# A change to a kernel

A Trainium2 kernel in raw Bass. Each change is traced through the code before it is run; then its result is given, and at the end why.

## The inputs

From the reference program:

~~~python
D_MODEL = 2048
BATCH = 1
SEQ = 256
DEPTH = 1
HEAD_DIM = 128
A_Q_HEADS = 8
A_KV_HEADS = 2
A_GROUP = A_Q_HEADS // A_KV_HEADS
A_HALF_WINDOW = 128
B_PATTERNS = ((128, 1), (512, 4), (2048, 16))
B_GROUPS = 3
B_HEADS_PER_GROUP = 4
B_HEADS = B_GROUPS * B_HEADS_PER_GROUP
B_HALF_SPAN = 64
N_BUCKETS = 32
MAX_DISTANCE = 1024
N_ATTN_HEADS = A_Q_HEADS + B_HEADS
PEER_HEADS = 8
PEER_NKEYS = 128
PEER_EXPERTS = PEER_NKEYS * PEER_NKEYS
PEER_QDIM = 256
PEER_TOPK = 16
PEER_TOKEN_BLOCK = 128
EPS = 1e-6
A_Q_W = A_Q_HEADS * HEAD_DIM
A_KV_W = A_KV_HEADS * HEAD_DIM
B_W = B_HEADS * HEAD_DIM
B_OUT_W = B_HEADS_PER_GROUP * HEAD_DIM
IN_WIDTH = A_Q_W + 2 * A_KV_W + 3 * B_W + 2 * D_MODEL
kernel_name = "hybrid_gated_swa_dilated_peer"
_drawn_inputs = setup_inputs
def setup_inputs(seed: int = 0) -> dict:
    key = jax.random.key(seed)
    ks = jax.random.split(key, 16)
    f32 = jnp.float32
    nrm = lambda k, shape, scale: jax.random.normal(k, shape, f32) * scale
    return {
        "x": nrm(ks[0], (BATCH, SEQ, D_MODEL), 1.0),
        "rel_bias": nrm(ks[1], (N_BUCKETS, N_ATTN_HEADS), 0.5),
        "norm_mix_g": 1.0 + nrm(ks[2], (DEPTH, D_MODEL), 0.01),
        "w_in": nrm(ks[3], (DEPTH, D_MODEL, IN_WIDTH), D_MODEL ** -0.5),
        "sink_a": nrm(ks[4], (DEPTH, A_Q_HEADS), 0.5),
        "w_oa": nrm(ks[5], (DEPTH, A_Q_W, D_MODEL), A_Q_W ** -0.5),
        "w_ob": nrm(ks[6], (DEPTH, B_OUT_W, D_MODEL), B_OUT_W ** -0.5),
        "w_out": nrm(ks[7], (DEPTH, D_MODEL, D_MODEL), D_MODEL ** -0.5),
        "norm_ffn_g": 1.0 + nrm(ks[8], (DEPTH, D_MODEL), 0.01),
        "peer_wq": nrm(ks[9], (DEPTH, D_MODEL, PEER_HEADS * PEER_QDIM), D_MODEL ** -0.5),
        "peer_keys": nrm(ks[10], (DEPTH, PEER_HEADS, 2, PEER_NKEYS, PEER_QDIM // 2), (PEER_QDIM // 2) ** -0.5),
        "peer_u": nrm(ks[11], (DEPTH, PEER_EXPERTS, D_MODEL), D_MODEL ** -0.5),
        "peer_v": nrm(ks[12], (DEPTH, PEER_EXPERTS, D_MODEL), PEER_HEADS ** -0.5),
        "norm_final_g": 1.0 + nrm(ks[13], (D_MODEL,), 0.01),
    }
def setup_inputs(seed=0):
    import zlib
    import numpy as np
    out = dict(_drawn_inputs(seed))
    spreads = {}
    factors = {'norm_mix_g': 6.396, 'sink_a': 8.0, 'norm_ffn_g': 22.984, 'norm_final_g': 30.776}
    for name, (base, spread) in spreads.items():
        noise = np.random.default_rng([zlib.crc32(name.encode()), seed]).standard_normal(out[name].shape)
        drawn = base * np.exp(spread * noise) if base else spread * noise
        out[name] = __import__('jax').numpy.asarray(drawn.astype(out[name].dtype))
    for name, factor in factors.items():
        out[name] = (out[name] * factor).astype(out[name].dtype)
    return out
~~~

## The kernel

This version passes the check below. Parts that the changes do not touch are left out, as marked.

~~~python
from contextlib import ExitStack
import numpy as np
import concourse.bass as bass
from concourse import mybir
F32 = mybir.dt.float32
F32R = mybir.dt.float32r
BF16 = mybir.dt.bfloat16
U32 = mybir.dt.uint32
ALU = mybir.AluOpType
ACT = mybir.ActivationFunctionType
AX = mybir.AxisListType
P = 128
T = 256
TT = T // P
D = 2048
KT = D // P
HD = 128
A_Q, A_KV = 8, 2
A_GROUP = A_Q // A_KV
B_G, B_S = 3, 4
B_H = B_G * B_S
HEADS = A_Q + B_H
# ... lines 23 to 25 left out
PH, NK, TOPK = 8, 128, 16
# ... lines 27 to 33 left out
N_QK, N_V, N_GATE = A_Q + B_H + A_KV + B_H, A_KV + B_H, 2 * KT
CHUNKS = {"qk": 2 * N_QK, "v": 2 * N_V, "gate": 2 * N_GATE, "o": KT + KT // 2,
          "out": 2 * KT, "pq": 2 * HC, "u": 2 * NK, "down": 2 * NK}
BLOCKS = {"qk": N_QK, "v": N_V, "gate": N_GATE, "o": KT, "out": KT, "pq": HC, "u": NK}
# ... lines 38 to 43 left out
UPPER0 = {"qk": 0, "out": BLOCK0["o"], "u": BLOCK0["o"] + KT}
N_BIAS = 384
N_DELTA = 512
# ... lines 47 to 64 left out
def head_kinds():
    kinds = np.zeros((1 + B_G, HEADS), np.float32)
# ... lines 67 to 73 left out
S = 32
TD = T - S
COPIES = P // S
PICKS = PH * TOPK // COPIES
STEPS = 2 * PICKS
PAIRS = TD // 2
# ... lines 80 to 101 left out
WEIGHED = (STEPS - (UG - UR) - 2 * (CHUNKS["u"] // BODY - UG) + 1) // 2
def dots_of(it, s):
# ... lines 104 to 106 left out
    return (n,) if s % 2 and n < STEPS else ()
def adds_of(c, half):
    first, apart = (2, 7 / 2) if half else ((WEIGHED + 2) * BODY, 11 / 4)
    return tuple(m for m in range(PICKS) if first + int(m * apart) == c)
# ... lines 111 to 123 left out
        self.eng, self.sem, self.base, self.n, self.it, self.per, self.first = eng, sem, 0, 0, None, 0, 0
    def loop(self, it, per, first=0):
        self.it, self.per, self.first, self.n = it, per, first, 0
# ... lines 127 to 129 left out
        self.it, self.n = None, 0
# ... lines 131 to 140 left out
def run(eng, body, name, *fs, steps=None, per=0, carried=(), carry=False, peel=1):
    count = CHUNKS[name] // BODY
    def late(it, s):
        for f, lag in fs:
            if s >= lag or not (isinstance(it, int) and it == 0):
                f(it, s - lag)
    def first(it, s):
        carried_out(carried, s)
        late(it, s)
    body(name, 0, first)
    for it in range(1, peel):
        body(name, it, late)
    if steps:
        steps.flat()
    if peel < count:
        with eng.Fori(peel, count) as it:
            if steps:
                steps.loop(it, per, peel)
            body(name, it, late)
        if steps:
            steps.end_loop(count - peel)
    left = [(f, lag, count) for f, lag in fs]
    if carry:
        return left
    for s in range(BODY):
        carried_out(left, s)
    if steps:
        steps.flat()
def carried_out(left, s):
    for f, lag, count in left:
        if s < lag:
            f(count, s - lag)
def build(nc, A, out):
    with ExitStack() as ctx:
# ... lines 175 to 181 left out
        ARENA = MOVE + 32 * KB
# ... lines 183 to 190 left out
        move_u = at("move_u", MOVE, [P, KT, 2 * TD], F32R)
# ... lines 192 to 204 left out
        g_ffn = small("g_ffn", [P, KT])
# ... lines 206 to 211 left out
        rstd_in = nc.alloc_sbuf_tensor_at("rstd_in", [P, T], F32, offset=one_at)
# ... lines 213 to 216 left out
        act_now = [at(f"act_now{i}", (one_at, MOVE + 16 * KB)[i // 2] + i % 2 * 2 * KB, [P, 2 * TD], F32R) for i in range(ACTS)]
        qk = at("qk", ARENA, [P, N_QK, T])
        v_nat = at("v_nat", ARENA + 34 * KB, [P, TT, N_V, HD])
        gates = at("gates", ARENA + 48 * KB, [P, 2 * KT, T])
        bias = at("bias", ARENA + 80 * KB, [P, HEADS, N_BIAS])
# ... lines 222 to 229 left out
        table_sb = at("table_sb", ARENA + 118 * KB, [N_ROWS, HEADS])
        line_sb = at("line_sb", ARENA + 110 * KB, [HEADS, N_DELTA])
        ssq = at("ssq", ARENA + 122 * KB, [P, T])
        mean = at("mean", ARENA + 123 * KB, [P, T])
        rstd = at("rstd", ARENA + 124 * KB, [P, T])
        work = at("work", ARENA + 125 * KB, [P, T])
# ... lines 236 to 238 left out
        x1 = at("x1", ARENA + 16 * KB, [P, KT, T])
        sq1 = [at(f"sq1{i}", ARENA + (108 + i) * KB, [P, T]) for i in range(2)]
        move2 = at("move2", ARENA + 48 * KB, [P, KT, 2 * T], F32R)
        xr = at("xr", ARENA, [P, KT, T])
# ... lines 243 to 265 left out
        act = at("act", ARENA, [P, NK, TD])
        hs4 = at("hs4", ARENA + 112 * KB, [P, KT, P])
# ... lines 268 to 272 left out
        idx = at("idx", MOVE + 31 * KB, [P, STEPS], U32)
        dots = at("dots", MOVE + 31 * KB + 256, [P, STEPS])
        gates_s = at("gates_s", MOVE + 31 * KB + 512, [P, PICKS])
        w_s = at("w_s", MOVE + 31 * KB + 640, [P, PICKS])
        fold = at("fold", MOVE + 31 * KB + 768, [P, S])
# ... lines 278 to 284 left out
        line_dram = nc.dram_tensor("line_scratch", [HEADS * N_DELTA], F32)
# ... lines 286 to 297 left out
        line_sum, line_ready, line_out = sem("line_sum"), sem("line_ready"), sem("line_out")
        rescaled = sem("rescaled")
        sq_ready, ssq_ready, ssq_sum = sem("sq_ready"), sem("ssq_ready"), sem("ssq_sum")
        inv_ready, root_ready = sem("inv_ready"), sem("root_ready")
# ... lines 302 to 305 left out
        rstd_done, rstd_turned, rstd_kept = sem("rstd_done"), sem("rstd_turned"), sem("rstd_kept")
        xr_ready, h2_hi, h2_ready = sem("xr_ready"), sem("h2_hi"), sem("h2_ready")
# ... lines 308 to 323 left out
        hs_ready, rows_turned, rows_kept, sel_in = sem("hs_ready"), sem("rows_turned"), sem("rows_kept"), sem("sel_in")
# ... lines 325 to 340 left out
        def _(sp):
            def load(name, it, s, first=False):
                c = CHUNK0[name] + BODY * it + s
                if not first:
                    sp.wait_ge(lo_ready, c - RAW + 1)
                src = A["w_" + name][bass.ds(BODY * it + s, 1), :, :].rearrange("a p n -> p (a n)")
                sp.dma_start(raw[s][:], src).then_inc(raw_landed[s], 16)
            def load_x(q):
                sp.dma_start(x_t[:, 4 * q:4 * q + 4, :], A["x_t"][:, 4 * q:4 * q + 4, :]).then_inc(x_in[q], 16)
            sp.dma_start(g_mix[:], A["g_mix"]).then_inc(g_in, 16)
            load_x(0)
            load("qk", 0, 0, first=True)
            load_x(1)
            load_x(2)
            load("qk", 0, 1, first=True)
            load_x(3)
            load("qk", 0, 2, first=True)
            load("qk", 0, 3, first=True)
            sp.dma_start(rows_sb[:], A["bias_rows"]).then_inc(small_in, 16)
            sp.dma_start(table_sb[0:N_BUCKETS, :], A["rel_bias"]).then_inc(small_in, 16)
            sp.dma_start(table_sb[N_BUCKETS:N_ROWS, :], A["head_kinds"]).then_inc(small_in, 16)
            sp.dma_start(ident[:], A["ident"]).then_inc(const_in, 16)
            sp.dma_start(g_ffn[:], A["g_ffn"]).then_inc(const_in, 16)
            sp.dma_start(sinks[:], spread(A["sink_a"], A_Q)).then_inc(const_in, 16)
# ... lines 365 to 372 stand in the diff
            for n in range(HEADS // SLANT):
                sp.dma_start(bias[:, n * SLANT:(n + 1) * SLANT, :], slant(line_dram, n * SLANT, SLANT)
                             ).then_inc(bias_in, 16)
                for s in range(BODY):
                    load("qk", n + 3, s)
            with sp.Fori(HEADS // SLANT + 3, CHUNKS["qk"] // BODY) as it:
                for s in range(BODY):
                    load("qk", it, s)
            for name in ("v", "gate"):
                with sp.Fori(0, CHUNKS[name] // BODY) as it:
                    for s in range(BODY):
                        load(name, it, s)
            with sp.Fori(0, 2) as it:
                for s in range(BODY):
                    load("o", it, s)
            sp.wait_ge(att_ready, 4)
            sp.dma_start(x_again[:], A["x_t"]).then_inc(x_again_in, 16)
            with sp.Fori(2, CHUNKS["o"] // BODY) as it:
                for s in range(BODY):
                    load("o", it, s)
            with sp.Fori(0, CHUNKS["out"] // BODY) as it:
# ... lines 394 to 397 left out
            sp.wait_ge(merged_lo, KT)
            sp.dma_start(keys_sb[:], A["keys"]).then_inc(keys_in, 16)
            for s in range(BODY):
                load("pq", 1, s)
            sp.wait_ge(x1_ready, KT)
            sp.dma_start(x1_dram.ap(), flat(x1[:])).then_inc(x1_out, 16)
            sp.dma_start(sel[:], A["sel"]).then_inc(sel_in, 16)
            sp.dma_start(fold[:], A["fold"]).then_inc(sel_in, 16)
            with sp.Fori(2, CHUNKS["pq"] // BODY) as it:
                for s in range(BODY):
                    load("pq", it, s)
            with sp.Fori(0, CHUNKS["u"] // BODY) as it:
# ... lines 410 to 414 left out
            sp.wait_ge(x1_out, 16)
            sp.wait_ge(move_free, 1)
            kept = x1_dram.ap().rearrange("p (k t) -> p k t", k=KT)
            with sp.Fori(2, 2 + KT // 2) as it:
                for s in range(BODY):
                    load("down", it, s)
                    if s == 1:
                        pair = bass.ds(it * 2 - 4, 2)
                        sp.dma_start(x2[:, pair, :], kept[:, pair, :]).then_inc(x2_in, 16)
            with sp.Fori(2 + KT // 2, CHUNKS["down"] // BODY) as it:
                for s in range(BODY):
                    load("down", it, s)
            for n in range(4):
                sp.wait_ge(y_dve, n + 1)
                part = slice(4 * n, 4 * n + 4)
                sp.dma_start(out[:, part, :], x2[:, part, :]).then_inc(y_out, 16)
            sp.wait_ge(y_out, 16 * 4)
        @block.gpsimd
        def _(pool):
            pool.wait_ge(rescaled, 1)
            pool.wait_ge(block_summed, BLOCK0["v"] + 2)
            with pool.Fori(0, A_Q) as h:
                pool.wait_ge(scores_done, h + 1)
                nc.gpsimd.tensor_copy(q_now[:, 0, :], pick1(qk, h)).then_inc(q_staged, 1)
            with pool.Fori(0, B_S) as s:
                pool.wait_ge(scores_done, s + A_Q + 1)
                heads = qk[:, A_Q:A_Q + B_H, :].rearrange("p (g s) t -> p g s t", s=B_S)
                nc.gpsimd.tensor_copy(q_now[:], heads[:, :, bass.ds(s, 1), :].rearrange("p g a t -> p g (a t)")
                                      ).then_inc(q_staged, 1)
                pool.wait_ge(vn_ready, N_V + 2)
                pool.wait_ge(pv_done, s + A_Q)
                for tt in range(TT):
                    vs = v_nat[:, tt, A_KV:, :].rearrange("p (g s) d -> p g s d", s=B_S)
                    nc.gpsimd.tensor_copy(v_now[:, tt, :, :], vs[:, :, bass.ds(s, 1), :].rearrange("p g a d -> p g (a d)")
                                          ).then_inc(v_staged, 1)
# ... lines 450 to 465 stand in the diff
                if table == "w_down":
                    pool.wait_ge(dot_done, min(STEPS, STEPS - 1 + n))
                    if n >= 2:
                        pool.wait_ge(row_added, n - 1)
                lines = A[table].rearrange("c p n -> (c p) n") if table == "w_down" else A[table]
                nc.gpsimd.indirect_dma_start(rows[n % 2][:], None, lines,
                                             bass.IndirectOffsetOnAxis(ap=idx[:, n:n + 1], axis=0)
                                             ).then_inc(row_landed[n % 2], 16)
            pool.wait_ge(idx_ready, 1)
            gather("u_rows", 0)
            gather("u_rows", 1)
            pool.wait_ge(found_turned, 3)
# ... lines 478 to 480 left out
            pool.wait_ge(experts_ready, 2)
            gather("u_rows", 2)
            for n in range(PAIRS):
                if n % BODY == 2:
                    gather("u_rows", n // BODY + 3)
                if n >= 2:
                    pool.wait_ge(gates_spread, n - 1)
                for t in (2 * n, 2 * n + 1):
                    ins = nc.gpsimd.tensor_scalar(one_j[n % 2][:, t % 2, :], iota128[:], j_t[:, t:t + 1], gate_t[:, t:t + 1],
                                                  ALU.is_equal, ALU.mult)
                ins.then_inc(one_j_ready, 1)
            pool.wait_ge(gates_spread, PAIRS)
# ... lines 493 to 506 stand in the diff
                slot = s % RAW
                a.wait_ge(raw_landed[slot], it * 16 + (cb // 4 + s // 4) * 16 + 16)
                a.wait_ge(chunk_used, it * BODY + cb + s + 1)
                nc.scalar.copy(hi[slot][:], raw[slot][:]).then_inc(hi_ready, 1)
            def upper_of(b, e, used, multiplied_to=None, w=T):
                a.wait_ge(chunk_used, used + RAW)
                if multiplied_to is not None:
                    a.wait_ge(multiplied, multiplied_to)
                a.wait_ge(block_summed, b + 1)
                nc.scalar.copy(upper[e][:, 0:w], ps[e][:, w:2 * w]).then_inc(upper_ready, 1)
            def body(name, it, after=None, used_by=None):
                c0, b0 = CHUNK0[name], BLOCK0[name]
                for s in range(BODY):
# ... lines 520 to 526 left out
                    elif s % 2:
                        upper_of(it * 2 + b0 + s // 2, s // 2, it * BODY + c0 + s + 1,
                                 it * 2 + s // 2 - J_KEPT + 1 if used_by else None, TD if name == "u" else T)
# ... lines 530 to 535 left out
            a.wait_ge(g_in, 16)
            for k in range(KT):
                if k % 4 == 0:
                    a.wait_ge(x_in[k // 4], 16)
                if k in (4, 8):
                    hi_of(0, 0, k // 4 - 1)
                nc.scalar.activation(move[:, k, 0:T], x_t[:, k, :], ACT.Copy, scale=g_mix[:, k:k + 1]).then_inc(x_hi, 1)
            def square_x(it, s):
                if s < 2:
                    for q in (2 * s, 2 * s + 1):
                        part = slice(4 * q, 4 * q + 4)
                        nc.scalar.activation(x_sq[:, part, :], x_t[:, part, :], ACT.Square).then_inc(sq_ready, 1)
            def line_and_root(it, s):
# ... lines 549 to 554 stand in the diff
            body("qk", 0, square_x)
            body("qk", 1, line_and_root)
            with a.Fori(2, CHUNKS["qk"] // BODY) as it:
                body("qk", it)
            def keep_v(it, s):
                if s % 2:
                    n, e = it * 2 + s // 2, s // 2 % 2
                    a.wait_ge(vt_turned, n + 3)
                    nc.scalar.copy(v_nat[:, :, bass.ds(n, 1), :].rearrange("p t a d -> p t (a d)"),
                                   ps[6 + e][:, 0:T].rearrange("p (t d) -> p t d", t=TT)).then_inc(vn_ready, 1)
            left = run(a, body, "v", (keep_v, 3), carry=True)
            def heads_a(h, s):
                if s == 0:
# ... lines 568 to 576 left out
                if s == 3:
                    a.wait_ge(pv_done, h + 1)
                    nc.scalar.copy(pick1(qk, h), ps[5][:, 0:T]).then_inc(o_ready, 1)
            body("gate", 0, lambda h, s: (carried_out(left, s), heads_a(h, s)))
            with a.Fori(1, A_Q) as h:
                body("gate", h, heads_a)
            def slot(s4, last=False):
                def heads_b(half):
                    def f(it, s):
                        if last and half == 1 and s < 3:
# ... lines 587 to 589 left out
                            nc.scalar.copy(att[:, lo_:hi_, 0:T], qk[:, lo_:hi_, :]).then_inc(att_hi, 1)
# ... lines 591 to 600 left out
                        if half == 1 and s == 3:
                            a.wait_ge(pv_done, s4 + A_Q + 1)
                            nc.scalar.copy(pick1(qk, s4 + A_Q), ps[5][:, 0:T]).then_inc(o_ready, 1)
# ... lines 604 to 611 left out
            nc.scalar.copy(att[:, A_Q + B_S - 1, 0:T], qk[:, A_Q + B_S - 1, :]).then_inc(att_hi, 1)
# ... lines 613 to 631 left out
            left = [(last_merged, 1, 0)]
            def keep_raw(it, s):
                if s % 2:
                    n = it * 2 + s // 2
                    a.wait_ge(x1_ready, n + 1)
                    nc.scalar.activation(move2[:, bass.ds(n, 1), 0:T].rearrange("p a t -> p (a t)"), pick1(x1, n), ACT.Copy,
                                         scale=g_ffn[:, bass.ds(n, 1)]).then_inc(raw_hi, 1)
            def square(it, s):
                if s % 2:
                    n = it * 2 + s // 2
                    a.wait_ge(sq_added, n + 1)
                    nc.scalar.activation(sq1[s // 2 % 2][:], pick1(x1, n), ACT.Square).then_inc(x1_sq, 1)
            a.wait_ge(const_in, 16 * 4)
            left = run(a, body, "out", (keep_raw, 1), (square, 1), carried=left, carry=True,
                       peel=CHUNKS["out"] // BODY)
            def root2(it, s):
                if it == 0 and s == 2:
                    nc.scalar.preload_act_table(ACT.Sqrt)
                if it == 1 and s == 0:
                    a.wait_ge(inv_ready, 2)
                    nc.scalar.activation(rstd[:], work[:], ACT.Sqrt).then_inc(root_ready, 1)
                if it == 2 and s == 2:
                    a.wait_ge(rstd_turned, 1)
                    nc.scalar.copy(rstd_tok[:], ps[5][:, 0:T].rearrange("p (t k) -> p t k", t=TT)[:, :, 0]).then_inc(rstd_kept, 1)
            def keep_h2(it, s):
                k = it * BODY + s - H2_0
# ... lines 658 to 663 stand in the diff
                    a.wait_ge(key_scores, n + 3)
                    a.wait_ge(top_ready, n + 1)
                    nc.scalar.copy(score[e][:], ps[6 + e][:, 0:T].rearrange("p (t k) -> p t k", t=TT)).then_inc(score_ready, 1)
            def keep_top(it, s):
                if s % 2:
                    n, e = it * 2 + s // 2, s // 2 % 2
                    a.wait_ge(top_ready, n + 3)
                    nc.scalar.copy(top_s[:].rearrange("p t h c k -> p t (h c) k")[:, :, bass.ds(n, 1), :]
                                   .rearrange("p t a k -> p t (a k)"), top_now[e][:])
                    nc.scalar.copy(top_i[:].rearrange("p t h c k -> p t (h c) k")[:, :, bass.ds(n, 1), :]
                                   .rearrange("p t a k -> p t (a k)"), idx_now[e][:]).then_inc(top_kept, 1)
            def keep_rows(it, s):
# ... lines 676 to 679 left out
            left = run(a, body, "pq", (root2, 0), (keep_h2, 0), (keep_scores, 3), (keep_rows, 3), (keep_top, 4),
                       carried=left, carry=True, peel=CHUNKS["pq"] // BODY)
            def gelu_of(j, e, dst):
                a.wait_ge(block_summed, j + BLOCK0["u"] + 3)
                nc.scalar.activation(dst, upper[e][:, 0:TD], ACT.Gelu).then_inc(act_ready, 1)
# ... lines 685 to 690 left out
            body("u", 0, lambda it, s: (carried_out(left, s), gelu_kept(it, s) if s else None))
            def exp_of(tt):
                a.wait_ge(best_ready, TT - tt)
                nc.scalar.activation(found_g[:, tt, :], found_g[:, tt, :], ACT.Exp, scale=rstd_tok[:, tt:tt + 1]
# ... lines 695 to 699 left out
            def gelu_and_index(it, s):
                gelu_kept(it, s)
                if s == 3:
                    a.wait_ge(e_turned, 1)
                    for q in range(COPIES):
                        own = slice(q * S, (q + 1) * S)
                        nc.scalar.copy(idx[own, :].rearrange("p (c m) -> p c m", c=2),
                                       ps[7][own, 0:2 * P].rearrange("p (c k) -> p c k", c=2)[:, :, own])
                        ins = nc.scalar.copy(gates_s[own, :], ps[7][own, 2 * P + q * S:2 * P + (q + 1) * S])
# ... lines 709 to 724 left out
            def gelu(it, s):
                if s == 0:
                    gelu_of(it * 2 - 1, 1, upper[1][:, 0:TD])
                if s == 2:
                    gelu_of(it * 2, 0, upper[0][:, 0:TD])
            def gelu_split(j, e):
                t = 2 * pairs_before(j)
                a.wait_ge(block_summed, j + BLOCK0["u"] + 3)
                if t < TD:
                    nc.scalar.activation(act[:, j, t:TD], upper[e][:, t:TD], ACT.Gelu)
# ... lines 735 to 750 left out
            def act_hi_of(it, s, j):
                nc.scalar.copy(act_now[s % ACTS][:, 0:TD], pick1(act, j)).then_inc(act_hi_ready, 1)
# ... lines 753 to 762 left out
            gelu_of(NK - 1, 1, upper[1][:, 0:TD])
            def down(it, half, last=False, after=None):
                for s in range(BODY):
                    if not (last and s >= 2):
                        hi_of(CHUNK0["down"], it, s + 2)
                        if isinstance(it, int) and it == 0 and s == 0:
# ... lines 769 to 783 left out
            def scale_tile(n):
                return nc.scalar.activation(x2[:, n, :], x2[:, n, :], ACT.Copy, scale=g_final[:, n:n + 1])
            def kept_tiles(it, s):
                n = it - HALF - 1
                if s == 3 and n < 2:
                    part = slice(4 * n, 4 * n + 4)
                    nc.scalar.activation(sq2[:, part, :], x2[:, part, :], ACT.Square).then_inc(x2_sq, 1)
# ... lines 791 to 816 left out
            for n in range(KT // 2, KT):
                a.wait_ge(x2_sq, n - KT // 2 + 3)
                scale_tile(n).then_inc(x2_scaled, 1)
                if n == KT - 2:
                    a.wait_ge(inv_ready, 3)
                    nc.scalar.activation(rstd2[:], work2[:], ACT.Sqrt).then_inc(root_ready, 1)
        @block.vector
        def _(v):
# ... lines 825 to 834 left out
            def normed_sum_of(b, bank, dst):
# ... lines 836 to 838 left out
                nc.vector.tensor_tensor(dst, upper[bank][:], rstd_in[:], ALU.mult).then_inc(block_summed, 1)
            def rsqrt_of(m, w, r, n):
                nc.vector.reciprocal(w, m).then_inc(inv_ready, 1)
                root_of(m, w, r, n)
            def root_of(m, w, r, n):
                v.wait_ge(root_ready, n)
                for o, x0, x1_ in ((w, r, r), (w, w, m)):
                    did(nc.vector.tensor_tensor(o, x0, x1_, ALU.mult))
                    wait()
                did(nc.vector.tensor_scalar(w, w, -0.5, 1.5, ALU.mult, ALU.add))
                wait()
                did(nc.vector.tensor_tensor(r, r, w, ALU.mult))
                wait()
# ... lines 852 to 864 left out
            def x_lo(k):
                v.wait_ge(x_hi, k + 1)
                ins = nc.vector.scalar_tensor_tensor(out=move[:, k, T:2 * T], in0=x_t[:, k, :], scalar=g_mix[:, k:k + 1],
                                                     in1=move[:, k, 0:T].bitcast(F32), op0=ALU.mult, op1=ALU.subtract)
# ... lines 869 to 875 left out
            def rest_of_x(it, s):
                if not isinstance(it, int) or it:
# ... lines 878 to 880 left out
                        x_lo(k)
                if s == 2:
                    for q in range(2):
                        v.wait_ge(sq_ready, 2 * q + 2)
                        did(nc.vector.tensor_tensor(x_sq[:, 8 * q:8 * q + 4, :], x_sq[:, 8 * q:8 * q + 4, :],
                                                    x_sq[:, 8 * q + 4:8 * q + 8, :], ALU.add))
                if s == 3:
                    wait()
                    did(nc.vector.tensor_tensor(x_sq[:, 0:4, :], x_sq[:, 0:4, :], x_sq[:, 8:12, :], ALU.add))
                    wait()
                    nc.vector.tensor_tensor(x_sq[:, 0:2, :], x_sq[:, 0:2, :], x_sq[:, 2:4, :], ALU.add).then_inc(ssq_ready, 1)
            def norm1():
# ... lines 893 to 904 stand in the diff
                        sum_of("qk", n, s // 2 % 2, pick1(qk, n))
                    else:
# ... lines 907 to 913 stand in the diff
            def keep_vt(it, s):
                if s % 2:
                    n, e = it * 2 + s // 2, s // 2 % 2
                    v.wait_ge(vt_turned, n + 1)
                    normed_sum_of(n + BLOCK0["v"], e, v_t[e][:])
            left = run(v, body, "v", (keep_vt, 1), carried=left, carry=True)
            def biased(h, g, u, bank, off):
                rows = bias[:, bass.ds(h, 1), N_BIAS - off - T:N_BIAS - off]
                did(nc.vector.scalar_tensor_tensor(
                    out=prob[:, u, g, ::-1], in0=ps[bank][:, u * T:(u + 1) * T][:, ::-1], scalar=SCALE,
                    in1=flat(rows), op0=ALU.mult, op1=ALU.add))
            def keep_gate(it, s):
# ... lines 926 to 928 left out
            def divided(n, w):
                did(nc.vector.reciprocal(stat[:, 6:8], stat[:, 2:4]))
                wait()
                for u in range(2):
                    nc.vector.tensor_scalar(prob[:, u, 0:w, :], prob[:, u, 0:w, :], stat[:, 6 + u:7 + u], None, ALU.mult
                                            ).then_inc(prob_ready, 1)
            v.wait_ge(bias_in, 16 * (HEADS // SLANT))
            def heads_a(h, s):
                if isinstance(h, int):
                    carried_out(left, s)
                if s or not isinstance(h, int):
# ... lines 940 to 987 left out
            def split_att(n):
                lo_, hi_ = ATT_PARTS[n]
                v.wait_ge(att_hi, n + 1)
                nc.vector.tensor_tensor(att[:, lo_:hi_, T:2 * T], qk[:, lo_:hi_, :], att[:, lo_:hi_, 0:T].bitcast(F32),
# ... lines 992 to 998 left out
            def weigh(c):
                kind, i = O_ORDER[c]
                v.wait_ge(chunk_used, CHUNK0["o"] + c + 1 + RAW)
                if kind == "b":
                    v.wait_ge(sig_ready, 2 * i + 2)
                    for n in (2 * i, 2 * i + 1):
                        nc.vector.tensor_tensor(gates[:, KT + n, :], ps[2 + n % 2][:, 0:T], gates[:, KT + n, :], ALU.mult
                                                ).then_inc(gated_b, 1)
                else:
                    v.wait_ge(sig_ready, i + 1)
                    nc.vector.tensor_tensor(merged[i % 4][:], ps[i % 2][:, 0:T], gates[:, i, :], ALU.mult
# ... lines 1010 to 1033 left out
            left = [(last_merged, 2, 0)]
# ... lines 1035 to 1037 left out
            def keep_x1(it, s):
                if s % 2:
                    n = it * 2 + s // 2
                    sum_of("out", n, s // 2 % 2, pick1(x1, n))
                    v.wait_ge(block_summed, n + BLOCK0["out"] + 3)
                    nc.vector.tensor_tensor(pick1(x1, n), pick1(x1, n), pick1(x_again, n), ALU.add).then_inc(x1_ready, 1)
# ... lines 1044 to 1049 left out
            def split_raw(it, s):
                if s % 2:
                    n = it * 2 + s // 2
                    v.wait_ge(raw_hi, n + 1)
                    nc.vector.scalar_tensor_tensor(
                        out=move2[:, bass.ds(n, 1), T:2 * T].rearrange("p a t -> p (a t)"), in0=pick1(x1, n),
                        scalar=g_ffn[:, bass.ds(n, 1)],
                        in1=move2[:, bass.ds(n, 1), 0:T].rearrange("p a t -> p (a t)").bitcast(F32),
                        op0=ALU.mult, op1=ALU.subtract).then_inc(raw_ready, 1)
            left = run(v, body, "out", (keep_x1, 1), (split_raw, 2), (add_square, 2), carried=left, carry=True)
            def norm2(it, s):
                if it == 1 and s == 0:
                    v.wait_ge(ssq_sum, 2)
                    did(nc.vector.tensor_scalar(mean[:], ps[5][:, 0:T], 1.0 / D, EPS, ALU.mult, ALU.add))
                    wait()
                    nc.vector.reciprocal(work[:], mean[:]).then_inc(inv_ready, 1)
# ... lines 1066 to 1071 stand in the diff
                    v.wait_ge(h2_hi, k + 1)
                    nc.vector.scalar_tensor_tensor(out=move_u[:, k, TD:2 * TD], in0=xr[:, k, 0:TD], scalar=g_ffn[:, k:k + 1],
                                                   in1=move_u[:, k, 0:TD].bitcast(F32), op0=ALU.mult, op1=ALU.subtract
                                                   ).then_inc(h2_ready, 1)
            def rank(it, s):
                if s % 2:
                    n, e = it * 2 + s // 2, s // 2 % 2
                    v.wait_ge(score_ready, n + 3)
                    v.wait_ge(top_kept, n + 1)
                    top, idx, sc = top_now[e], idx_now[e], score[e]
                    settle()
                    for tt in range(TT):
# ... lines 1084 to 1098 left out
            left = run(v, body, "pq", (norm2, 0), (split_h2, 1), (rank, 4), steps=me, per=16, carried=left, carry=True,
                       peel=CHUNKS["pq"] // BODY)
            def keep_u(it, s):
                if s == 0:
                    sum_of("u", it * 2 - 1, 1, upper[1][:, 0:TD], TD)
                if s == 2:
                    sum_of("u", it * 2, 0, upper[0][:, 0:TD], TD)
            def rank(b, s):
                tt, h = (1, b - 1) if b <= PH else (0, b - PH - 1)
                own = slice(h * TOPK, (h + 1) * TOPK)
                s0, s1 = top_s[:, tt, h, 0, :], top_s[:, tt, h, 1, :]
                best_s, best_at = found_g[:, tt, own], best_j[:, tt, own]
                if s == 0:
                    wait()
                    did(nc.vector.tensor_tensor(cand[:, 0:4 * TOPK].rearrange("p (a b) -> p a b", b=TOPK),
                                                s0[:, 0:4].unsqueeze(2).to_broadcast([P, 4, TOPK]),
                                                s1.unsqueeze(1).to_broadcast([P, 4, TOPK]), ALU.add))
                    did(nc.vector.tensor_tensor(cand[:, 4 * TOPK:8 * TOPK].rearrange("p (b a) -> p b a", b=4)[:, :, 4:TOPK],
                                                s0[:, 4:TOPK].unsqueeze(1).to_broadcast([P, 4, TOPK - 4]),
                                                s1[:, 0:4].unsqueeze(2).to_broadcast([P, 4, TOPK - 4]), ALU.add))
# ... lines 1119 to 1129 left out
            def pick_of(tt, n):
# ... lines 1131 to 1137 left out
                if n == 2:
                    did(nc.vector.tensor_tensor(apart[:], lo4, hi4, ALU.subtract))
                    return did(nc.vector.tensor_scalar(beyond[:], hi4, 4.0, 4.0, ALU.is_ge, ALU.mult))
                if n == 3:
                    return did(nc.vector.scalar_tensor_tensor(out=apart[:], in0=hi4, scalar=4.0, in1=apart[:],
                                                              op0=ALU.is_ge, op1=ALU.mult))
# ... lines 1144 to 1148 left out
                c, part = (n - 6) // 6, (n - 6) // 3 % 2
                heads, own = slice(part * PH // 2, (part + 1) * PH // 2), slice(part * 64, part * 64 + 64)
                found = [P, PH // 2 * TOPK, TOPK]
                if n % 3 == 0:
                    return did(nc.vector.tensor_tensor(pick[:].rearrange("p h k a -> p (h k) a"),
                                                       at_ij[:, c, own].unsqueeze(2).to_broadcast(found),
                                                       iota16[:].unsqueeze(1).to_broadcast(found), ALU.is_equal))
                if n % 3 == 1:
                    return did(nc.vector.tensor_tensor(pick[:], pick[:], top_i[:, tt, heads, c, :].unsqueeze(2)
                                                       .to_broadcast([P, PH // 2, TOPK, TOPK]), ALU.mult))
                return did(nc.vector.tensor_reduce(found_ij[:, c, tt, own], pick[:].rearrange("p h k a -> p (h k) a"), AX.X, ALU.add))
            def softmax_of(tt, step):
# ... lines 1161 to 1166 left out
                if step == 1:
                    nc.vector.tensor_tensor(g, g, first_s[:].unsqueeze(2).to_broadcast(over), ALU.subtract).then_inc(best_ready, 1)
# ... lines 1169 to 1171 left out
                if step == 3:
                    did(nc.vector.reciprocal(total, total))
                if step == 4:
                    did(nc.vector.tensor_tensor(g, g, total.unsqueeze(2).to_broadcast(over), ALU.mult))
            def experts_of(b, s):
# ... lines 1177 to 1187 left out
                if (b, s) == PAIR_AT[0]:
                    wait()
                    did(nc.vector.scalar_tensor_tensor(out=e_pair[:, 0, :], in0=found_ij[:, 1, 1, :], scalar=float(NK),
                                                       in1=found_ij[:, 0, 1, :], op0=ALU.mult, op1=ALU.add))
# ... lines 1192 to 1194 left out
            body("u", 0, lambda it, s: (carried_out(left, s), keep_u(it, s) if s else None))
# ... lines 1196 to 1203 left out
            def dot_of(n):
                v.wait_ge(row_landed[n % 2], 16 * (n // 2 + 1))
                c = n // PICKS * CW
                nc.vector.tensor_tensor_reduce(rows[n % 2][:], rows[n % 2][:], h_rows[:, c:c + CW], 1.0, 0.0, ALU.mult, ALU.add,
# ... lines 1208 to 1221 left out
            def ones_of(it, s):
# ... lines 1223 to 1225 left out
                x = ps[5][:, 2 * n:2 * n + 2].unsqueeze(2).to_broadcast([P, 2, P])
                nc.vector.tensor_tensor(one_i[:], x, iota128[:].unsqueeze(1).to_broadcast([P, 2, P]), ALU.is_equal
                                        ).then_inc(one_i_ready, 1)
            def gated_of(n):
# ... lines 1230 to 1233 left out
                nc.vector.tensor_tensor(a2, a2, ps[SPREAD_BANKS[n % SPREADS]][:, 0:2 * P].rearrange("p (u j) -> p u j", u=2)[:, :, 0:j],
                                        ALU.mult).then_inc(gated, 1)
            def multiplied_of(j, e, t=TD):
                v.wait_ge(act_ready, j + 1)
                row = pick1(act, j)
                nc.vector.tensor_tensor(row[:, 0:t], row[:, 0:t], upper[e][:, 0:t], ALU.mult).then_inc(multiplied, 1)
# ... lines 1240 to 1262 left out
            def act_lo_of(it, s, j):
                v.wait_ge(act_hi_ready, it * BODY + (s + 1))
                nc.vector.tensor_tensor(act_now[s % ACTS][:, TD:2 * TD], pick1(act, j), act_now[s % ACTS][:, 0:TD].bitcast(F32),
# ... lines 1266 to 1276 left out
            sum_of("u", NK - 1, 1, upper[1][:, 0:TD], TD)
            multiplied_of(NK - 1, 1)
            def weights_at(it, s):
                if (it, s) == (WEIGHED, 1):
                    v.wait_ge(dot_done, STEPS)
                    nc.vector.tensor_tensor(w_s[:], dots[:, 0:PICKS], dots[:, PICKS:STEPS], ALU.add).then_inc(w_summed, 1)
                if (it, s) == (WEIGHED + 1, 1):
                    v.wait_ge(w_gelu, 1)
                    v.wait_ge(idx_ready, 1)
                    nc.vector.tensor_tensor(w_s[:], w_s[:], gates_s[:], ALU.mult).then_inc(w_ready, 1)
            def rows_at(it, s, half):
                for m in adds_of((it - HALF * half) * BODY + s, half):
                    n = half * PICKS + m
                    own = acc[:, half * CW:(half + 1) * CW]
                    v.wait_ge(row_landed[n % 2], 16 * (PICKS + n // 2 + 1))
                    if m == 0:
                        v.wait_ge(w_ready, 1)
                        nc.vector.tensor_scalar(own, rows[n % 2][:], w_s[:, 0:1], None, ALU.mult).then_inc(row_added, 1)
                    else:
                        v.wait_ge(row_added, n)
                        nc.vector.scalar_tensor_tensor(out=own, in0=rows[n % 2][:], scalar=w_s[:, m:m + 1], in1=own,
                                                       op0=ALU.mult, op1=ALU.add).then_inc(row_added, 1)
# ... lines 1299 to 1308 left out
            def add_upper(n):
                v.wait_ge(tile_added, n + 1)
                nc.vector.tensor_tensor(x2[:, n, :], x2[:, n, :], ps[n % (KT // 2)][:, TD:2 * TD + S], ALU.add).then_inc(x2_ready, 1)
            def keep_tiles(half):
                for d in range(KT // 2):
# ... lines 1314 to 1318 left out
                    nc.vector.tensor_tensor(x2[:, n, 0:TD], x2[:, n, 0:TD], ps[d][:, 0:TD], ALU.add).then_inc(tile_added, 1)
# ... lines 1320 to 1333 left out
            did(nc.vector.tensor_scalar(mean2[:], ps[0][:, 0:T], 1.0 / D, EPS, ALU.mult, ALU.add))
            wait()
            rsqrt_of(mean2[:], work2[:], rstd2[:], 3)
            v.sem_inc(rstd2_ready, 1)
            for q in range(4):
                v.wait_ge(x2_scaled, max(1, 4 * q - 4 + 1))
                part = x2[:, 4 * q:4 * q + 4, :]
                nc.vector.tensor_tensor(part, part, rstd2[:].unsqueeze(1).to_broadcast([P, 4, T]), ALU.mult).then_inc(y_dve, 1)
        @block.tensor
        def _(pe):
# ... lines 1344 to 1376 left out
            def body(name, it, src=move, after=None, before=None, there=None, how=products):
                c0, b0 = CHUNK0[name], BLOCK0[name]
                wide = {"w": TD} if name == "u" else {}
# ... lines 1380 to 1409 left out
            def line_and_squares(it, s):
                if s == 0:
                    pe.wait_ge(small_in, 16 * 3)
                    nc.tensor.matmul(ps[6][0:HEADS, :], table_sb[:], rows_sb[:], start=True, stop=True).then_inc(line_sum, 1)
# ... lines 1414 to 1419 left out
            body("qk", 0, there=x_there)
            body("qk", 1, after=line_and_squares)
            with pe.Fori(2, CHUNKS["qk"] // BODY) as it:
                body("qk", it)
            pe.wait_ge(line_ready, 1)
# ... lines 1425 to 1433 left out
            left = run(pe, after_body, "v", (turn_v, 2), carry=True)
# ... lines 1435 to 1457 left out
            def head(h, kv, carried=()):
# ... lines 1459 to 1462 left out
                scores(h, 1, lambda g: qk[:, A_Q + B_H + kv, :], 2)
# ... lines 1464 to 1467 left out
            head(0, 0, carried=left)
# ... lines 1469 to 1471 left out
            with pe.Fori(0, B_S) as s4:
# ... lines 1473 to 1475 left out
                scores(s4 + A_Q, B_G, lambda g: pick1(qk, s4 + (A_Q + B_H + A_KV + g * B_S)), 2)
# ... lines 1477 to 1505 left out
            def squares_and_rstd(it, s):
# ... lines 1507 to 1509 left out
                if it == 2 and s == 0:
                    pe.wait_ge(rstd_done, 1)
                    for tt in range(TT):
                        ins = nc.tensor.transpose(ps[5][:, tt * P:(tt + 1) * P], rstd[:, tt * P:(tt + 1) * P], ident[:])
                    ins.then_inc(rstd_turned, 1)
            def score_keys(it, s):
                if s % 2:
                    n, e = it * 2 + s // 2, s // 2 % 2
                    pe.wait_ge(block_summed, n + (BLOCK0["pq"] + 3))
                    pe.wait_ge(score_ready, n + 1)
                    for tt in range(TT):
                        ins = nc.tensor.matmul(ps[6 + e][:, tt * NK:(tt + 1) * NK], query[e][:, tt * P:(tt + 1) * P],
                                               pick1(keys_sb, n), start=True, stop=True)
                    ins.then_inc(key_scores, 1)
# ... lines 1524 to 1530 stand in the diff
                            ins = nc.tensor.transpose(ps[ROW_BANKS[g]][:, k * P:(k + 1) * P], hs4[:, 4 * g + k, :], ident[:])
                        ins.then_inc(rows_turned, 1)
            def pq_there(it, s):
                if it == 0 and s == 2:
                    pe.wait_ge(keys_in, 16)
            def pq_body(name, it, after):
                body(name, it, src=move2, after=after, before=pq_there, there=raw_there, how=added)
            left = run(pe, pq_body, "pq", (squares_and_rstd, 0), (turn_rows, 0), (score_keys, 2), carry=True,
                       peel=CHUNKS["pq"] // BODY)
            pe.wait_ge(h2_ready, KT)
            body("u", 0, after=lambda it, s: carried_out(left, s))
            with pe.Fori(1, INDEXED) as it:
# ... lines 1543 to 1555 left out
            def spread_gates(it, s):
# ... lines 1557 to 1559 left out
                if not (isinstance(it, int) and it == U0):
# ... lines 1561 to 1572 left out
            def highs(s, d, begins=False, ends=False):
                return nc.tensor.matmul(ps[d][:, 0:2 * TD], hi[s % RAW][:, d * P:(d + 1) * P], act_now[s % ACTS][:], start=begins,
                                        stop=ends)
            def lows(s, d):
                return nc.tensor.matmul(ps[d][:, 0:TD], lo[s % LOS][:, d * P:(d + 1) * P], act_now[s % ACTS][:, 0:TD], start=False,
# ... lines 1578 to 1616 left out
            def last_body(it, half):
                down_chunk(it, 0)
                pe.wait_ge(row_added, PICKS * (half + 1))
                for d in range(8):
                    nc.tensor.matmul(ps[d][:, 2 * TD:2 * TD + S], acc[:, (8 * half + d) * P:(8 * half + d + 1) * P], fold[:],
# ... lines 1622 to 1676 left out
def kernel(**inputs):
# ... lines 1678 to 1685 left out
    arrays = {
        "x_t": x_t,
        "g_mix": np.ascontiguousarray(f["norm_mix_g"][0].reshape(KT, P).T),
        "g_ffn": np.ascontiguousarray(f["norm_ffn_g"][0].reshape(KT, P).T),
        "g_final": np.ascontiguousarray(f["norm_final_g"].reshape(KT, P).T),
        "ident": np.eye(P, dtype=np.float32),
        "sel": np.ascontiguousarray(np.tile(np.eye(P, dtype=np.float32)[:, P - S:], (1, COPIES))),
        "fold": np.tile(np.eye(S, dtype=np.float32), (COPIES, 1)),
# ... lines 1694 to 1706 left out
        "w_down": np.ascontiguousarray(f["peer_v"][0].reshape(NK, NK, 2, CW).transpose(2, 1, 0, 3).reshape(-1, P, CW)),
# ... lines 1708 to 1714 left out
~~~

## The check

Each version is built for the chip and then run in the instruction-level simulator with its race detector on. The run must end, and the outputs must be finite and agree with the reference within bounds. A version can fail by a data race, a semaphore race, a deadlock, NaN or inf, wrong values, a read of memory that it has not written, or a refusal by the build. The simulator fills memory that was never written with NaN and refuses most reads of bytes that still belong to an earlier tile.

## Change 1, to the kernel above

~~~diff
--- before.py
+++ after.py
@@ -365,8 +365,6 @@
             sp.dma_start(g_final[:], A["g_final"]).then_inc(const_in, 16)
             for s in range(BODY):
                 load("qk", 1, s)
-            sp.wait_ge(line_ready, 1)
-            sp.dma_start(line_dram.ap().rearrange("(h m) -> h m", h=HEADS), line_sb[:]).then_inc(line_out, 16)
             for s in range(BODY):
                 load("qk", 2, s)
             sp.wait_ge(line_out, 16)
@@ -450,16 +448,6 @@
             pool.wait_ge(x1_ready, KT)
             nc.gpsimd.iota(iota16[:], [[1, TOPK]], base=0, channel_multiplier=0,
                            allow_small_or_imprecise_dtypes=True).then_inc(iota_ready, 1)
-            pool.wait_ge(rstd_done, 1)
-            for q in range(4):
-                part = slice(4 * q, 4 * q + 4)
-                nc.gpsimd.tensor_tensor(xr[:, part, :], x1[:, part, :], rstd[:].unsqueeze(1).to_broadcast([P, 4, T]),
-                                        ALU.mult).then_inc(xr_ready, 1)
-            pool.wait_ge(xr_ready, 4)
-            nc.gpsimd.tensor_tensor(hs4[:].rearrange("p k (q t) -> p k q t", q=COPIES),
-                                    xr[:, :, TD:T].unsqueeze(2).to_broadcast([P, KT, COPIES, S]),
-                                    g_ffn[:].unsqueeze(2).unsqueeze(3).to_broadcast([P, KT, COPIES, S]), ALU.mult
-                                    ).then_inc(hs_ready, 1)
             def gather(table, n):
                 if table == "u_rows" and n >= 2:
                     pool.wait_ge(dot_done, n - 1)
@@ -493,14 +481,12 @@
             nc.gpsimd.memset(ones[:], 1.0).then_inc(ones_ready, 1)
             for n in range(PAIRS // BODY + 3, STEPS):
                 gather("u_rows", n)
-            for n in range(PICKS + 2):
+            for n in range(STEPS):
                 gather("w_down", n)
             pool.wait_ge(x2_sq, 2)
             for n in (4, 2, 1):
                 nc.gpsimd.tensor_tensor(sq2[:, 0:n, :], sq2[:, 0:n, :], sq2[:, n:2 * n, :], ALU.add).then_inc(sq_folded, 1)
                 pool.wait_ge(sq_folded, {4: 1, 2: 2, 1: 3}[n])
-            for n in range(PICKS + 2, STEPS):
-                gather("w_down", n)
         @block.scalar
         def _(a):
             def hi_of(cb, it, s):
@@ -549,6 +535,8 @@
                 if s == 1:
                     a.wait_ge(line_sum, 1)
                     nc.scalar.copy(line_sb[:], ps[6][0:HEADS, :]).then_inc(line_ready, 1)
+                    a.wait_ge(line_ready, 1)
+                    nc.scalar.dma_start(line_dram.ap().rearrange("(h m) -> h m", h=HEADS), line_sb[:]).then_inc(line_out, 16)
                 if s == 3:
                     a.wait_ge(inv_ready, 1)
                     nc.scalar.activation(rstd_in[:], work[:], ACT.Sqrt).then_inc(root_ready, 1)
@@ -658,6 +646,9 @@
                 if 0 <= k < KT:
                     a.wait_ge(xr_ready, k // 4 + 1)
                     nc.scalar.activation(move_u[:, k, 0:TD], xr[:, k, 0:TD], ACT.Copy, scale=g_ffn[:, k:k + 1]).then_inc(h2_hi, 1)
+                    nc.scalar.activation(hs4[:, k, :].rearrange("p (q t) -> p q t", q=COPIES),
+                                         xr[:, k, TD:T].unsqueeze(1).to_broadcast([P, COPIES, S]), ACT.Copy,
+                                         scale=g_ffn[:, k:k + 1]).then_inc(hs_ready, 1)
             def keep_scores(it, s):
                 if s % 2:
                     n, e = it * 2 + s // 2, s // 2 % 2
@@ -893,12 +884,16 @@
                 v.wait_ge(ssq_sum, 1)
                 did(nc.vector.tensor_scalar(mean[:], ps[5][:, 0:T], 1.0 / D, EPS, ALU.mult, ALU.add))
                 wait()
-                rsqrt_of(mean[:], work[:], rstd_in[:], 1)
+                nc.vector.reciprocal(work[:], mean[:]).then_inc(inv_ready, 1)
+            def norm1_applied():
+                root_of(mean[:], work[:], rstd_in[:], 1)
                 v.wait_ge(block_summed, BARE + 2)
                 nc.vector.tensor_tensor(qk[:, 0:BARE, :], qk[:, 0:BARE, :],
                                         rstd_in[:].unsqueeze(1).to_broadcast([P, BARE, T]), ALU.mult).then_inc(rescaled, 1)
                 v.sem_inc(halves_added, BARE)
             def keep_qk(it, s):
+                if s == -1 and isinstance(it, int) and it == 2:
+                    norm1_applied()
                 if s % 2:
                     n = it * 2 + s // 2
                     if isinstance(n, int) and n < BARE:
@@ -907,7 +902,7 @@
                         normed_sum_of(n + BLOCK0["qk"], s // 2 % 2, pick1(qk, n))
                 if s == 2 and isinstance(it, int) and it == 1:
                     norm1()
-            left = run(v, body, "qk", (rest_of_x, 0), (keep_qk, 1), carry=True, peel=2)
+            left = run(v, body, "qk", (rest_of_x, 0), (keep_qk, 1), carry=True, peel=3)
             v.wait_ge(const_in, 16 * 4)
             did(nc.vector.tensor_scalar(neg_sinks[:], sinks[:], -1.0, None, ALU.mult))
             me.flat()
@@ -1066,6 +1061,10 @@
                 if it == 1 and s == 1:
                     root_of(mean[:], work[:], rstd[:], 2)
                     v.sem_inc(rstd_done, 1)
+                if 1 <= it <= 4 and s == 2:
+                    part = slice(4 * it - 4, 4 * it)
+                    nc.vector.tensor_tensor(xr[:, part, :], x1[:, part, :], rstd[:].unsqueeze(1).to_broadcast([P, 4, T]),
+                                            ALU.mult).then_inc(xr_ready, 1)
             def split_h2(it, s):
                 k = it * BODY + s - H2_0
                 if 0 <= k < KT:
@@ -1524,7 +1523,7 @@
             def turn_rows(it, s):
                 for g, at_ in enumerate(ROWS_AT):
                     if it * BODY + s == at_:
-                        pe.wait_ge(hs_ready, 1)
+                        pe.wait_ge(hs_ready, 4 * g + 4)
                         if g == 3:
                             pe.wait_ge(rows_kept, 1)
                         for k in range(4):
~~~

### Trace

1. The hunks, in order.
 - SP: loses `sp.wait_ge(line_ready, 1)` and the `line_dram` store; keeps `sp.wait_ge(line_out, 16)`.
 - Pool: loses four `xr` products and the `hs4` product (`rstd_done`, `xr_ready`, `hs_ready`).
 - Pool: `w_down` gathers 34 to 63 move ahead of the `sq2` folds (`x2_sq`, `sq_folded`, `row_added`).
 - Scalar: `line_and_root` gains the `line_dram` store (`line_out`).
 - Scalar: `keep_h2` gains one `hs4` activation per k, incrementing `hs_ready`.
 - Vector: `norm1` splits in two; `norm1_applied` runs in `keep_qk` at `it == 2, s == -1`; the peel goes from 2 to 3.
 - Vector: `norm2` gains four `xr` products (`xr_ready`).
 - PE: `turn_rows` waits for `hs_ready` at 4g+4 instead of 1.

2. The line store. The scalar engine copies `line_sb` with `.then_inc(line_ready, 1)`, runs `a.wait_ge(line_ready, 1)`, and then issues the DMA, so the bytes have landed. The DMA adds 16 to `line_out`, whose only printed producer is now this one. SP waits for 16 before the slanted `bias` loads. Can SP block the copy? SP issues chunks of qk bodies 1 and 2 first, as before; the line matmul needs only `small_in` at 48, posted earlier. The Trainium skill allows a plain DMA from the ACT queue. Closed.

3. The Vector peel. `late` calls `f(it, s - lag)`, and `keep_qk` has lag 1. With `peel=3`, body 2 has an integer `it`, so s=0 calls `keep_qk(2, -1)` and the new test holds exactly once. `carried_out` uses count 68/4 = 17 and cannot meet it.

4. Does the order around block 3 hold? Calls: (0,1) stores n=0, (1,-1) stores n=1, (1,1) stores n=2, and (1,2) runs `norm1`. Then (2,-1) runs `norm1_applied`, and the same call has -1 % 2 = 1, giving n = 4 + (-1) = 3. The old code ran the whole norm after n=2 with `block_summed` at `BARE + 2`. A block from `BARE` on needs `rstd_in`, and the old wait had to be met with three blocks stored, so `BARE` is 3 if the counter starts at 2, as `n + BLOCK0["out"] + 3` after block n suggests. Then n=3 is the first normed block, and it comes after `norm1_applied` and `v.sem_inc(halves_added, BARE)`. The relative order is unchanged.

5. Do `work`, `mean` and `rstd_in` survive the gap? The reciprocal increments `inv_ready`; the scalar root waits for it and increments `root_ready`; `root_of` waits for 1 before rewriting `work`. Between them stands only the lo operation of body 2 s=0. `rest_of_x` at it=2 meets `if not isinstance(it, int) or it:`; the line under it is left out, but Fori trips take the same branch in the passing code. The scalar wait for `inv_ready` is at it=1 s=3, and Vector posts it at its own it=1 s=3 after that step's lo, so no cycle arises.

6. The `xr` products on Vector. `run` for "pq" peels all 32/4 = 8 bodies (`HC` being 16, as 8 heads of two keys give), so `it` is always an integer. At it=1 s=1 `root_of` ends with `did(...)` and `wait()`, so `rstd` is complete before it=1 s=2. Is `x1` complete? The squares wait behind every `x1` store (`sq_added`, `x1_ready`) and `ssq_sum` at 2 comes after them, so yes. The parts are 0:4, 4:8, 8:12 and 12:16 at it = 1, 2, 3, 4, and `xr_ready` reaches 1 to 4. That matters because the Trainium skill says Vector queue order does not make a same-engine read safe. The later Vector read in `split_h2` waits `h2_hi` at k+1, and the scalar producer waited `xr_ready` at k//4+1, so that read is ordered too.

7. Does writing `xr` hit live data? `xr` covers ARENA to +16 KB, which is `qk` tiles 0 to 15. Their readers feed attention, the o blocks, the out blocks and then `x1`, on which `rstd` depends. `x1` itself begins at +16 KB, so the two do not overlap. Closed.

8. The `hs4` activation. The input `xr[:, k, TD:T]` is [128, 32], broadcast to [128, 4, 32]; the output `hs4[:, k, :]` is 128 elements viewed as (q t). Both are fp32 SBUF, and Copy with a per-partition `scale` is already used one line above. The values are `xr * g_ffn`, as on Pool. The same `xr_ready` wait covers the read. `hs4` at +112 to +120 KB overlaps `table_sb`, read only by the early line matmul whose `line_sum` the scalar engine waited on.

9. The PE wait. Group g reads tiles 4g to 4g+3, and `hs_ready` at 4g+4 means k = 0 to 4g+3 are done, the single producer being the in-order scalar stream with completion increments. The data is therefore complete. The old Pool reads that this handshake ordered are gone; the new scalar reads of `xr` end with `hs_ready` at 16, awaited at g=3, before any `act` write from u blocks.

10. Could that wait make a cycle? PE at chunk `ROWS_AT[g]` needs the scalar engine past chunk `H2_0 + 4g + 3`, and an odd scalar step waits for PE's own chunk. A cycle arises if `ROWS_AT[g]` is below that. `ROWS_AT` and `H2_0` are left out. Printed bounds: `H2_0` is at most 16, so that k=15 fits chunk 31. Likewise scalar waits `xr_ready` m at chunk H2_0+4m-4, while Vector reaches the product at chunk 4m+2; this needs `H2_0` near 6 or more, less the hi lead of two. Neither is shown violated; this stays the open risk.

11. The gathers. n runs 0 to 63, and n=63 waits `row_added` at 62, so its slot's previous row, 61, is consumed. The folds then start after row 61: m=29 of half 1, at chunk 2 + int(29*3.5) = 103 of 128. Does Vector need a fold before that? Row additions wait for `row_landed`, and the printed use of the squares is `mean2` from `ps[0]`, a bank that holds down accumulators until half 1 ends. The readers of `sq_folded` are in left-out lines, but a matmul into that bank cannot come before chunk 103. `x2_sq` at 2 is met by it = HALF+2, and the fold's own waits of 1, 2 and 3 remain. Pool no longer has anything to gather after the folds, so no row waits for them.

12. The removed Pool waits. `rstd_done` is still used by PE; `idx_ready` still guards the first gather. Nothing printed on Pool after `iota16` reads `x1`, `xr` or `hs4`.

13. Weighing. No printed line gives a race, wrong value or illegal operand. The riskiest new access is PE's read of `hs4` tile by tile, closed by `pe.wait_ge(hs_ready, 4 * g + 4)`; the remaining doubt is a cycle through unseen `ROWS_AT` and `H2_0`, or an early `sq_folded` wait. The forecast is a pass.

Verdict before the run: it passes the check (chance of passing: 80 in 100).

### Result

The version passed the check. It also gave the right result on a Trainium2 chip.

## Why change 1 passed

A near version deadlocked:

~~~text
DeadlockException: Deadlock detected!
simulate(): machine quiescent with 5 timeline(s) still parked — deadlock:
  Core 0: DVE waits for an instruction of its own.
  The program has branches, so an instruction said to be still to come may never run.
  Core 0: DVE is stuck at I-14113 (FusedRegOps, just before kernel.py:830): halves_added (Sem132) is 1 and must be >= 4. DVE I-4942 (TensorTensor, kernel.py:828) adds 1 on each pass of its loop, and DVE is stuck in that loop at I-14113; 18 more instructions would add to it.
  Core 0: PL is stuck at I-775 (EventSemaphore): rescaled (Sem125) is 0 and must be >= 1. Nothing found on this core adds to it.
[cut]
~~~

From that version to this one:

~~~diff
--- before.py
+++ after.py
@@ -893,5 +893,5 @@
                 v.sem_inc(halves_added, BARE)
             def keep_qk(it, s):
-                if s == 3 and isinstance(it, int) and it == 1:
+                if s == -1 and isinstance(it, int) and it == 2:
                     norm1_applied()
                 if s % 2:
@@ -903,5 +903,5 @@
                 if s == 2 and isinstance(it, int) and it == 1:
                     norm1()
-            left = run(v, body, "qk", (rest_of_x, 0), (keep_qk, 1), carry=True, peel=2)
+            left = run(v, body, "qk", (rest_of_x, 0), (keep_qk, 1), carry=True, peel=3)
             v.wait_ge(const_in, 16 * 4)
             did(nc.vector.tensor_scalar(neg_sinks[:], sinks[:], -1.0, None, ALU.mult))
~~~

The easiest break is in how `late` calls `keep_qk`: `f(it, s - lag)` with lag 1 passes only -1, 0, 1 and 2 for the four steps of a body. The line that holds is `if s == -1 and isinstance(it, int) and it == 2:`, together with `peel=3`, which makes body 2 a Python integer. `norm1_applied` is then emitted once, after `norm1` at (1, 2) and ahead of block n = 2·2 - 1 = 3 in the same call.

The near version tested `s == 3` at `it == 1`, a value no call passes, so the function was never emitted. Its message fits: `rescaled` is 0 and "Nothing found on this core adds to it", because the only printed increment is in `norm1_applied`. `halves_added` is 1 and must be 4, because `v.sem_inc(halves_added, BARE)` is missing too; 4 - 1 = 3 is likely `BARE`. DVE stops inside its loop, where block 3 fell under `peel=2`, and Pool stops at `pool.wait_ge(rescaled, 1)`.

Keeping `peel=2` with the new test would also lose the call, since `it` would be a loop register (not run). The rule comes from the code of `run`; the message confirms it.

The trace in hindsight. The forecast was right. Step 3 decided it: it traced `keep_qk(2, -1)` under `peel=3` and found one emission; step 4 placed it before block 3. Step 4 inferred `BARE` as 3, and the near message's 1 against 4 supports that. Step 5 leaned on the unseen rest of `rest_of_x`, step 10 on the unseen `ROWS_AT` and `H2_0`, and step 11 on unseen readers of `sq_folded`. The pass settles that none of these deadlocks the simulated run, and the chip run gave the right result as well. Step 13 ranked PE's read of `hs4` as riskiest, while the near version broke at the gate of step 3.

To carry over. When a step is moved into a callback that runs with a lag and is gated on exact `(it, s)` values, list the values the driver really passes and which trips are peeled to integers. Confirm that the gated code is emitted exactly once, before the waits that need its increments.
